# A change to a kernel

A Trainium2 kernel in Tile for eight cores. Each change is traced through the code before it is run; then its result is given, and at the end why.

## The inputs

From the reference program:

~~~python
D_MODEL = 1024
BATCH = 1
SEQ = 1024
DEPTH = 1
ATTN_HEADS = 8
ATTN_HEAD_DIM = 64
ATTN_V_DIM = 2 * ATTN_HEAD_DIM
ATTN_WIDTH = ATTN_HEADS * 2 * ATTN_HEAD_DIM
Q_BLOCK = 128
CONV_WIDTH = 512
CONV_K = 3
POOL_WINDOWS = (2, 4, 8, 16)
POOL_GROUP = 128
POOL_WIDTH = POOL_GROUP * len(POOL_WINDOWS)
N_BRANCH = 3
D_FF = -(-8 * D_MODEL // (3 * 256)) * 256
EPS = 1e-6
OFF_Q = 0
OFF_K = OFF_Q + ATTN_WIDTH
OFF_V = OFF_K + ATTN_WIDTH
OFF_CB = OFF_V + ATTN_WIDTH
OFF_CC = OFF_CB + CONV_WIDTH
OFF_CH = OFF_CC + CONV_WIDTH
OFF_POOL = OFF_CH + CONV_WIDTH
OFF_GATE = OFF_POOL + POOL_WIDTH
IN_COLS = OFF_GATE + N_BRANCH * D_MODEL
kernel_name = "hybrid_diffattn_conv_pool_gated"
_drawn_inputs = setup_float32
def setup_float32(seed: int = 0) -> dict:
    key = jax.random.key(0)
    ks = jax.random.split(key, 24)
    f32 = jnp.float32
    nrm = lambda k, shape, fan_in: jax.random.normal(k, shape, f32) * fan_in ** -0.5
    gain = lambda k, shape: 1.0 + 0.02 * jax.random.normal(k, shape, f32)
    L, D = DEPTH, D_MODEL
    return {
        "x": jax.random.normal(ks[0], (BATCH, SEQ, D), f32),
        "g_pre_mix": gain(ks[1], (L, D)),
        "w_in": nrm(ks[2], (L, D, IN_COLS), D),
        "b_gate": 0.02 * jax.random.normal(ks[3], (L, N_BRANCH * D), f32),
        "lambda_q1": 0.1 * jax.random.normal(ks[4], (L, ATTN_HEAD_DIM), f32),
        "lambda_k1": 0.1 * jax.random.normal(ks[5], (L, ATTN_HEAD_DIM), f32),
        "lambda_q2": 0.1 * jax.random.normal(ks[6], (L, ATTN_HEAD_DIM), f32),
        "lambda_k2": 0.1 * jax.random.normal(ks[7], (L, ATTN_HEAD_DIM), f32),
        "subln_g": gain(ks[8], (L, ATTN_V_DIM)),
        "w_attn_proj": nrm(ks[9], (L, ATTN_WIDTH, D), ATTN_WIDTH),
        "conv_w": nrm(ks[10], (L, CONV_K, CONV_WIDTH), CONV_K),
        "w_conv_proj": nrm(ks[11], (L, CONV_WIDTH, D), CONV_WIDTH),
        "pool_w": nrm(ks[12], (L, len(POOL_WINDOWS), POOL_GROUP, POOL_GROUP), POOL_GROUP),
        "pool_scale": 1.0 + 0.1 * jax.random.normal(ks[13], (L, POOL_WIDTH), f32),
        "w_pool_proj": nrm(ks[14], (L, POOL_WIDTH, D), POOL_WIDTH),
        "w_out": nrm(ks[15], (L, D, D), D),
        "g_post_mix": gain(ks[16], (L, D)),
        "g_pre_ffn": gain(ks[17], (L, D)),
        "w_gate_up": nrm(ks[18], (L, D, 2 * D_FF), D),
        "w_down": nrm(ks[19], (L, D_FF, D), D_FF),
        "g_post_ffn": gain(ks[20], (L, D)),
    }
def setup_float32(seed=0):
    import zlib
    import numpy as np
    out = dict(_drawn_inputs(seed))
    spreads = {}
    factors = {'b_gate': 8.0,
     'lambda_k1': 4.161,
     'lambda_q2': 4.429,
     'subln_g': 6.254,
     'g_post_mix': 3.472,
     'g_pre_ffn': 3.462,
     'g_post_ffn': 18.538,
     'pool_scale': 2.692}
    for name, (base, spread) in spreads.items():
        noise = np.random.default_rng([zlib.crc32(name.encode()), seed]).standard_normal(out[name].shape)
        drawn = base * np.exp(spread * noise) if base else spread * noise
        out[name] = __import__('jax').numpy.asarray(drawn.astype(out[name].dtype))
    for name, factor in factors.items():
        out[name] = (out[name] * factor).astype(out[name].dtype)
    return out
def setup_inputs():
    return {k: jnp.asarray(v).astype(jnp.bfloat16) for k, v in setup_float32(0).items()}
~~~

## The kernel

This version passes the check below. Parts that the changes do not touch are left out, as marked.

~~~python
import numpy as np
from concourse import mybir
import concourse.bass as bass
from concourse.libnrt import PhysicalAddress, get_dma_mask_from_physical, logical_to_physical_core_id
BF = mybir.dt.bfloat16
F32 = mybir.dt.float32
AF = mybir.ActivationFunctionType
ALU = mybir.AluOpType
AX = mybir.AxisListType
ET = mybir.EngineType
G8 = [list(range(8))]
EPS = 1e-6
NEG = -30000.0
OFF_Q, OFF_K, OFF_V = 0, 1024, 2048
OFF_CB, OFF_CC, OFF_CH, OFF_POOL, OFF_GATE = 3072, 3584, 4096, 4608, 5120
DFF = 2816
KB = 1024
PIECES = ((0, 384), (384, 256), (640, 256), (896, 128))
def input_shard_spec():
    return {}
def _bands():
    bf = mybir.dt.np(BF)
    t = np.zeros((8, 128, 8, 128), np.float64)
    a = np.arange(128)
    dist = a[None, :] - a[:, None]
    for r in range(8):
        w = 2 ** (r // 2 + 1)
# ... lines 28 to 32 left out
        t[r, :, 5] = (dist + 128 < w) / w
        first = ((dist >= 0) & (dist < w)) / np.minimum(a + 1, w)[None, :] - (dist == 0)
        t[r, :, 6] = first.astype(bf).astype(np.float64)
        t[r, :, 7] = first - t[r, :, 6]
    return t.astype(bf)
def kernel(tc, ins, outs):
    nc = tc.nc
    out = outs[0]
    sync, act, dve, pool, pe = nc.sync, nc.scalar, nc.vector, nc.gpsimd, nc.tensor
    btab = nc.inline_tensor(_bands(), name="band_table")
    w_in = ins["w_in"][0]
    x_in = ins["x"][0]
    pid = sync.partition_id()
    with (
        tc.sbuf_pool(name="big", bufs=1) as big,
        tc.sbuf_pool(name="mix", bufs=1) as mix,
        tc.sbuf_pool(name="con", bufs=1) as con,
        tc.sbuf_pool(name="tmp", bufs=2) as tmp,
        tc.psum_pool(name="ps", bufs=1) as psp,
        tc.manual_schedule(),
    ):
        def bt(shape, dt, name, off):
            return big.tile(shape, dt, name=name, offset=off)
        def mt(shape, dt, name, off, **kw):
            return mix.tile(shape, dt, name=name, offset=off, **kw)
        def ps1(shape=(128, 512), dt=F32):
            return psp.tile(list(shape), dt, name="b1", tag="b1", bufs=4)
        def pso(dt=F32):
            return ps1((128, 128), dt)[:]
        def ps2():
            return psp.tile([128, 1024], F32, name="b2", tag="b2", bufs=2)
        xsh = [bt([128, 4, 1024], BF, f"xs{h}", 8 * h * KB) for h in range(2)]
        xs = lambda i: xsh[i // 4][:, i % 4, :]
        xT = bt([128, 8, 1024], BF, "xT", 16 * KB)
        wi = bt([128, 8, 1024], BF, "wi", 32 * KB)
        wap = bt([128, 8, 1024], BF, "wap", 48 * KB)
        wcp = bt([128, 4, 1024], BF, "wcp", 64 * KB)
        wpp = bt([128, 4, 1024], BF, "wpp", 72 * KB)
        wo = bt([128, 8, 1024], BF, "wo", 80 * KB)
        guf = [bt([128, 8, 2, 512], BF, f"gu{b}", (96 + 16 * b) * KB) for b in range(3)]
        T = 144
        def ld_x(i):
            sync.dma_start(out=xs(i), in_=x_in[i * 128:(i + 1) * 128, :])
        def ld_w(dst0, n, src0, mul):
            sync.dma_start(
                out=wi[:, :, dst0:dst0 + n],
                in_=w_in[:, bass.ds(pid * mul + src0, n)].rearrange("(k p) n -> p k n", p=128),
            )
        quad = con.tile([128, 128], F32, name="quad")
        rows = con.tile([32, 128], BF, name="rows")
        R_GPRE, R_GFFN, R_PSC, R_BG, R_SUB, R_LAM = 0, 8, 16, 20, 23, 24
        zero = con.tile([128, 128], BF, name="zero")
        dve.memset(zero[:], 0.0)
        pool.memset(rows[:], 0.0)
        ident = con.tile([128, 128], BF, name="ident")
        maskn = con.tile([128, 128], BF, name="maskn")
        pool.memset(ident[:], 0.0)
        pool.affine_select(out=ident[:], in_=ident[:], compare_op=ALU.not_equal, fill=1.0,
                           base=0, pattern=[[-1, 128]], channel_multiplier=1)
        ones = con.tile([128, 128], F32, name="ones")
        pool.memset(ones[:], 1.0)
        pool.memset(maskn[:], 0.0)
        pool.affine_select(out=maskn[:], in_=maskn[:], compare_op=ALU.is_ge, fill=NEG,
                           base=0, pattern=[[-1, 128]], channel_multiplier=1)
        mhalf = con.tile([128, 1], F32, name="mhalf")
        pool.memset(mhalf[:], -0.5)
        epst = con.tile([128, 1], F32, name="epst")
        pool.memset(epst[:], EPS)
        pool.memset(quad[:], 0.0)
        for k in range(-3, 4):
            pool.affine_select(out=quad[:], in_=quad[:], compare_op=ALU.not_equal, fill=1.0,
                               base=32 * k, pattern=[[-1, 128]], channel_multiplier=1)
        identS = con.tile([128, 128], BF, name="identS")
        maskS = con.tile([128, 128], BF, name="maskS")
        pool.memset(identS[:], 0.0)
        pool.memset(maskS[:], 0.0)
        for k in (64, -64):
            pool.affine_select(out=identS[:], in_=identS[:], compare_op=ALU.not_equal, fill=1.0,
                               base=k, pattern=[[-1, 128]], channel_multiplier=1)
        for h in range(2):
            r = slice(64 * h, 64 * h + 64)
            pool.affine_select(out=maskS[r, :], in_=maskS[r, :], compare_op=ALU.is_ge, fill=NEG,
                               base=0 if h else 64, pattern=[[-1, 128]], channel_multiplier=1)
        def row(r, src, n=1, w=128):
            sync.dma_start(out=rows[r:r + n, 0:w], in_=src)
        vec = lambda nm: ins[nm][0].rearrange("(c p) -> c p", p=128)
        ld_x(0)
        row(R_GPRE, vec("g_pre_mix"), 8)
        for i in range(1, 4):
            ld_x(i)
        ld_w(0, 128, OFF_Q, 128)
        ld_w(128, 128, OFF_K, 128)
        row(R_SUB, ins["subln_g"][0:1, :])
        row(R_BG, ins["b_gate"][0].rearrange("(c p) -> c p", p=1024)[:, bass.ds(pid * 128, 128)], 3)
        ld_w(256, 128, OFF_V, 128)
        row(R_LAM, ins["lambda_q1"][0:1, :], 1, 64)
        row(R_LAM + 1, ins["lambda_k1"][0:1, :], 1, 64)
        ld_x(4)
        row(R_LAM + 2, ins["lambda_q2"][0:1, :], 1, 64)
        row(R_LAM + 3, ins["lambda_k2"][0:1, :], 1, 64)
        ld_x(5)
        row(R_PSC, vec("pool_scale"), 4)
        row(R_GFFN, vec("g_pre_ffn"), 8)
        ld_x(6)
        ld_w(384, 64, OFF_CB, 64)
        ld_w(448, 64, OFF_POOL, 64)
        ld_w(512, 64, OFF_CC, 64)
        ld_w(576, 64, OFF_CH, 64)
        ld_x(7)
        cwb = con.tile([128, 3, 64], BF, name="cwb")
        sync.dma_start(out=cwb[:], in_=ins["conv_w"][0:1, :, bass.ds(pid * 64, 64)].to_broadcast([128, 3, 64]))
        for b in (1, 2, 0):
            ld_w(640 + 128 * b, 128, OFF_GATE + 1024 * b, 128)
        bands = mt([128, 8, 128], BF, "bands", 23 * KB)
        sync.dma_start(out=bands[:], in_=btab[bass.ds(pid, 1), :, :, :].rearrange("o p a b -> (o p) a b"))
        xown = con.tile([128, 1024], BF, name="xown")
        gpm = con.tile([128, 1024], BF, name="gpm")
        gpf = con.tile([128, 256], BF, name="gpf")
        poolw = mt([128, 4, 128], BF, "poolw", 25 * KB)
        sync.dma_start(out=xown[:], in_=x_in[bass.ds(pid * 128, 128), :])
        sync.dma_start(out=poolw[:], in_=ins["pool_w"][0].rearrange("g c d -> c g d"))
        sync.dma_start(out=wcp[:], in_=ins["w_conv_proj"][0].rearrange("(k p) n -> p k n", p=128))
        sync.dma_start(out=wpp[:], in_=ins["w_pool_proj"][0].rearrange("(k p) n -> p k n", p=128))
        for nm_, t_ in (("w_attn_proj", wap), ("w_out", wo)):
            for hf_ in range(2):
                sync.dma_start(out=t_[:, hf_ * 4:(hf_ + 1) * 4, :],
                               in_=ins[nm_][0][hf_ * 512:(hf_ + 1) * 512, :].rearrange("(k p) n -> p k n", p=128))
        sync.dma_start(out=gpm[:], in_=ins["g_post_mix"][0:1, :].to_broadcast([128, 1024]))
        for q in range(4):
            sync.dma_start(out=gpf[q * 32:(q + 1) * 32, :], in_=ins["g_post_ffn"][0:1, q * 256:(q + 1) * 256].to_broadcast([32, 256]))
        wgu = ins["w_gate_up"][0]
        def ld_gu(t, b, us=(0, 1), ks=((0, 8),)):
            n = min(512, DFF - b * 512)
            for u in us:
                for k0, k1 in ks:
                    sync.dma_start(out=t[:, k0:k1, u, :n],
                                   in_=wgu[k0 * 128:k1 * 128, u * DFF + b * 512:u * DFF + b * 512 + n].rearrange("(k p) n -> p k n", p=128))
        ld_gu(guf[0], 0)
        def rstd_of(dst, ss):
            pool.tensor_scalar(out=dst, in0=ss, scalar1=EPS, scalar2=None, op0=ALU.add)
            pool.tensor_tensor(out=dst, in0=dst, in1=mhalf[:].to_broadcast(list(dst.shape)), op=ALU.pow)
        cols = con.tile([128, 32], F32, name="cols")
        gpre = cols[:, R_GPRE:R_GPRE + 8]
        gffn = cols[:, R_GFFN:R_GFFN + 8]
        psc = cols[:, R_PSC:R_PSC + 4]
        bgh = con.tile([128, 3], F32, name="bgh")
        subs = con.tile([128, 1], F32, name="subs")
        nlam = con.tile([128, 1], F32, name="nlam")
        gprec = con.tile([128, 8], F32, name="gprec")
        def warm(cnt, one=False):
            p = ps1() if one else ps2()
            for n in range(cnt):
                pe.matmul(p[:, 0:128], zero[:], zero[:], start=True, stop=True)
        def small_g():
            p = psp.tile([128, 2048], BF, name="b2", tag="b2", bufs=2)
            pe.transpose(p[:, 0:8], rows[0:8, :], ident[0:8, 0:8])
            dve.tensor_copy(out=gprec[:], in_=p[:, 0:8])
        lp = con.tile([64, 2], F32, name="lp")
        def small_rest():
            p = ps1((128, 32), BF)
            pe.transpose(p[:], rows[:], ident[0:32, 0:32])
            dve.tensor_copy(out=cols[:], in_=p[:])
            for j in range(2):
                pool.tensor_tensor(out=lp[:, j:j + 1], in0=cols[0:64, R_LAM + 2 * j:R_LAM + 2 * j + 1],
                                   in1=cols[0:64, R_LAM + 2 * j + 1:R_LAM + 2 * j + 2], op=ALU.mult)
        def small_lam():
            p = ps1((128, 2))
            pe.matmul(p[:], ones[0:64, :], lp[:], start=True, stop=True)
            lexp = con.tile([128, 2], F32, name="lexp")
            act.activation(out=lexp[:], in_=p[:], func=AF.Exp)
            dve.scalar_tensor_tensor(out=nlam[:], in0=lexp[:, 1:2], scalar=-0.2, in1=lexp[:, 0:1], op0=ALU.add, op1=ALU.subtract)
            dve.tensor_scalar(out=subs[:], in0=cols[:, R_SUB:R_SUB + 1], scalar1=0.8, scalar2=None, op0=ALU.mult)
            dve.tensor_scalar(out=bgh[:], in0=cols[:, R_BG:R_BG + 3], scalar1=0.5, scalar2=None, op0=ALU.mult)
        xss = con.tile([128, 8], F32, name="xss")
        xr = con.tile([128, 8], F32, name="xr")
        xs3b = con.tile([128, 1], F32, name="xs3b")
        Rb = bt([128, 512], F32, "Rb", 4 * KB)
        dg = bt([128, 8, 128], BF, "dg", 6 * KB)
        xhl = con.tile([128, 8], F32, name="xhl")
        xhb = con.tile([128, 4], BF, name="xhb")
        onesb = con.tile([128, 128], BF, name="onesb")
        pool.memset(onesb[:], 1.0)
        def junk_of(eng, w=1024):
            n = "ja" if eng is act else "jd"
            return tmp.tile([128, 1024], BF, name=n, tag=n, bufs=1)[:, :w]
        def sq(i, eng):
            junk = junk_of(eng)
            if eng is act:
                act.activation(out=junk, in_=xs(i), func=AF.Square, scale=1.0 / 32, accum_out=xss[:, i:i + 1])
            else:
                dve.scalar_tensor_tensor(out=junk, in0=xs(i), scalar=1.0 / 1024, in1=xs(i),
                                         op0=ALU.mult, op1=ALU.mult, accum_out=xss[:, i:i + 1])
        def rs4(h):
            s = slice(4 * h, 4 * h + 4)
            rstd_of(xr[:, s], xss[:, s])
        def xfirst():
            pts = [ps1((128, 1024), BF) for _ in range(4)]
            for i in range(4):
                for c in range(8):
                    pe.transpose(pts[c // 2][:, (c % 2) * 512 + i * 128:(c % 2) * 512 + (i + 1) * 128], xs(i)[:, c * 128:(c + 1) * 128], ident[:])
                if i < 3:
                    sq(i, dve if i % 2 else act)
            hv = slice(0, 512), slice(512, 1024)
            act.activation(out=junk_of(act, 512), in_=xs(3)[:, hv[0]], func=AF.Square, scale=1.0 / 32, accum_out=xss[:, 3:4])
            dve.scalar_tensor_tensor(out=junk_of(dve, 512), in0=xs(3)[:, hv[1]], scalar=1.0 / 1024, in1=xs(3)[:, hv[1]],
                                     op0=ALU.mult, op1=ALU.mult, accum_out=xs3b[:])
            pool.tensor_tensor(out=xss[:, 3:4], in0=xss[:, 3:4], in1=xs3b[:], op=ALU.add)
            rs4(0)
            for c in (0, 4, 1, 5, 2, 6, 3, 7):
                src = pts[c // 2][:, (c % 2) * 512:(c % 2) * 512 + 512]
                if c < 4:
                    dve.tensor_scalar(out=xT[:, c, 0:512], in0=src, scalar1=gprec[:, c:c + 1], scalar2=None, op0=ALU.mult)
                else:
                    act.activation(out=xT[:, c, 0:512], in_=src, func=AF.Copy, scale=gprec[:, c:c + 1])
        def rmm():
            dve.tensor_copy(out=xhb[:], in_=xr[:, 0:4])
            for i in range(4):
                dve.tensor_scalar(out=dg[:, i, :], in0=ident[:], scalar1=xr[:, i:i + 1], scalar2=None, op0=ALU.mult)
            dve.tensor_tensor(out=xhl[:, 0:4], in0=xr[:, 0:4], in1=xhb[:], op=ALU.subtract)
            for i in range(4):
                dve.tensor_scalar(out=dg[:, 4 + i, :], in0=ident[:], scalar1=xhl[:, i:i + 1], scalar2=None, op0=ALU.mult)
            p = ps1()
            for i in range(2):
                pe.matmul(p[:], onesb[:], dg[:, 4 * i:4 * i + 4, :].rearrange("p a b -> p (a b)"), start=(i == 0), stop=(i == 1))
            act.copy(out=Rb[:], in_=p[:])
        def xnorm1():
            rs4(1)
        def xscale1():
            act.activation(out=xs(7), in_=xs(7), func=AF.Copy, scale=xr[:, 7:8])
            for i in range(4, 7):
                dve.tensor_scalar(out=xs(i), in0=xs(i), scalar1=xr[:, i:i + 1], scalar2=None, op0=ALU.mult)
        def xtrans1(c0, c1):
            for c in range(c0, c1, 2):
                pt = ps1((128, 1024), BF) if c < 6 else psp.tile([128, 2048], BF, name="b2", tag="b2", bufs=2)
                for cc_ in range(2):
                    for j in range(4):
                        pe.transpose(pt[:, (4 * cc_ + j) * 128:(4 * cc_ + j + 1) * 128], xsh[1][:, j, (c + cc_) * 128:(c + cc_ + 1) * 128], ident[:])
                for cc_ in range(2):
                    d = xT[:, c + cc_, 512:1024]
                    sr = pt[:, cc_ * 512:(cc_ + 1) * 512]
                    if c % 4 == 0:
                        dve.tensor_scalar(out=d, in0=sr, scalar1=gprec[:, c + cc_:c + cc_ + 1], scalar2=None, op0=ALU.mult)
                    else:
                        act.activation(out=d, in_=sr, func=AF.Copy, scale=gprec[:, c + cc_:c + cc_ + 1])
        qT = bt([128, 1024], BF, "qT", (T + 0) * KB)
        kT = bt([128, 1024], BF, "kT", (T + 2) * KB)
        V = bt([128, 8, 128], BF, "V", (T + 4) * KB)
        def proj_T(col, h, two=False):
            p = ps2()[:, 0:512] if two else ps1()
            for n, k in enumerate((0, 4, 1, 5, 2, 6, 3, 7)):
                pe.matmul(p[:], wi[:, k, col:col + 128], xT[:, k, h * 512:(h + 1) * 512], start=(n == 0), stop=(n == 7))
            return p
        def qk(h, col, dst):
            p = proj_T(col, h)
            d = dst[:, h * 512:(h + 1) * 512]
            if h == 0:
                return lambda: dve.scalar_tensor_tensor(out=d, in0=p[:], scalar=1.0 if col else 0.125, in1=Rb[:], op0=ALU.mult, op1=ALU.mult)
            if col:
                dve.tensor_copy(out=d, in_=p[:])
            else:
                act.activation(out=d, in_=p[:], func=AF.Copy, scale=0.125)
        def v_(h):
            p = ps1()
            for j in range(4):
                s = 4 * h + j
                for k in range(8):
                    pe.matmul(p[:, j * 128:(j + 1) * 128], xT[:, k, s * 128:(s + 1) * 128], wi[:, k, 256:384],
                              start=(k == 0), stop=(k == 7))
            if h:
                act.copy(out=V[:, 4:8, :], in_=p[:].rearrange("p (a b) -> p a b", a=4))
                return
            def evac():
                for j in range(4):
                    act.activation(out=V[:, j, :], in_=p[:, j * 128:(j + 1) * 128], func=AF.Copy, scale=xr[:, j:j + 1])
            return evac
        GP = bt([128, 8, 128], BF, "GP", 0)
        Uc = bt([128, 8, 64], F32, "Uc", 2 * KB)
        UW = bt([128, 3, 8, 64], BF, "UW", 8 * KB)
        cps = bt([128, 8, 128], BF, "cps", 11 * KB)
        ucs = []
        def uc():
            for f in ucs:
                f()
            ucs.clear()
        def cp(h, b, two=False, late=False):
            p = ps2()[:, 0:512] if two else ps1()
            for j in range(2):
                s = 4 * h + 2 * b + j
                for k in range(8):
                    pe.matmul(p[:, j * 256:(j + 1) * 256], xT[:, k, s * 128:(s + 1) * 128], wi[:, k, 384:640],
                              start=(k == 0), stop=(k == 7))
            hc = tmp.tile([128, 2, 64], F32, name="hc")
            s0 = 4 * h + 2 * b
            pv = p[:].rearrange("p (a b) -> p a b", a=2)
            if h:
                act.copy(out=GP[:, s0:s0 + 2, :], in_=pv[:, :, 0:128])
                act.copy(out=hc[:], in_=pv[:, :, 192:256])
                dve.tensor_tensor(out=Uc[:, s0:s0 + 2, :], in0=pv[:, :, 128:192], in1=hc[:], op=ALU.mult)
            else:
                for j in range(2):
                    r = xr[:, s0 + j:s0 + j + 1]
                    act.activation(out=GP[:, s0 + j, :], in_=pv[:, j, 0:128], func=AF.Copy, scale=r)
                    act.activation(out=hc[:, j, :], in_=pv[:, j, 192:256], func=AF.Copy, scale=r)
                def umul():
                    for j in range(2):
                        r = xr[:, s0 + j:s0 + j + 1]
                        dve.scalar_tensor_tensor(out=Uc[:, s0 + j, :], in0=pv[:, j, 128:192], scalar=r, in1=hc[:, j, :],
                                                 op0=ALU.mult, op1=ALU.mult)
                ucs.append(umul)
                if not late:
                    uc()
        def taps(*js):
            for j in js:
                pool.tensor_tensor(out=UW[:, j], in0=Uc[:], in1=cwb[:, j:j + 1, :].to_broadcast([128, 8, 64]), op=ALU.mult)
        def convpool(mid):
            f = lambda t: t.rearrange("p a b -> p (a b)")
            p = ps1()
            pe.matmul(p[:, 0:64], bands[:, 6, :], GP[:, 0, 64:128], start=True, stop=False)
            pe.matmul(p[:, 0:64], bands[:, 7, :], GP[:, 0, 64:128], start=False, stop=True)
            p3 = p[:].rearrange("p (a b) -> p a b", a=8)
            pe.matmul(p3[:, 1:8, :], bands[:, 4, :], GP[:, 1:8, 64:128], start=True, stop=False)
            pe.matmul(p3[:, 1:8, :], bands[:, 5, :], GP[:, 0:7, 64:128], start=False, stop=True)
            act.copy(out=cps[:, :, 64:128], in_=p3)
            mid()
            p = ps1()
            pe.matmul(p[:], bands[:, 0, :], f(UW[:, 1]), start=True, stop=False)
            pe.matmul(p[:], bands[:, 1, :], f(UW[:, 0]), start=False, stop=False)
            pe.matmul(p[:, 64:], bands[:, 2, :], f(UW[:, 1, 0:7]), start=False, stop=False)
            pe.matmul(p[:, 64:], bands[:, 3, :], f(UW[:, 0, 0:7]), start=False, stop=False)
            pe.matmul(p[:], ident[:], f(UW[:, 2]), start=False, stop=True)
            dve.tensor_tensor(out=cps[:, :, 0:64], in0=p[:].rearrange("p (a b) -> p a b", a=8), in1=GP[:, :, 0:64], op=ALU.mult)
        ats = bt([128, 8, 128], BF, "ats", (T + 14) * KB)
        atr = mt([128, 8, 128], BF, "atr", 13 * KB)
        cpr = mt([128, 2, 512], BF, "cpr", 15 * KB)
        gts = mt([128, 3, 8, 128], BF, "gts", 0)
        gt2 = mt([128, 8, 2, 128], BF, "gt2", 17 * KB)
        gta = mt([128, 8, 128], BF, "gta", 21 * KB)
        def gate(h, g, two=False, late=False):
            p = proj_T(640 + g * 128, h, two)
            def ev():
                t = tmp.tile([128, 512], F32, name="gt", tag="f32s", bufs=2)
                if h == 0:
                    dve.tensor_tensor(out=t[:], in0=p[:], in1=Rb[:], op=ALU.mult)
                act.activation(out=t[:], in_=p[:] if h else t[:], func=AF.Tanh, scale=0.5, bias=bgh[:, g:g + 1])
                fins.append(lambda: dve.tensor_scalar(out=gts[:, g, 4 * h:4 * h + 4, :].rearrange("p a b -> p (a b)"), in0=t[:],
                                                      scalar1=0.5, scalar2=0.5, op0=ALU.mult, op1=ALU.add))
            return ev if late else ev()
        fins = []
        def fin():
            for f in fins:
                f()
            fins.clear()
        st_ = {}
        def S(i):
            W = (i + 1) * 128
            if i < 4:
                s = ps2()
                sc = [s[:, 0:W], s[:, 512:512 + W]]
            else:
                sc = [ps2()[:, 0:W] for _ in range(2)]
            for c in range(2):
                for n0 in range(0, W, 512):
                    n = min(512, W - n0)
                    pe.matmul(sc[c][:, n0:n0 + n], qT[c * 64:(c + 1) * 64, i * 128:W], kT[c * 64:(c + 1) * 64, n0:n0 + n],
                              start=True, stop=(n0 + n < W))
            for e in range(2):
                for c in range(2):
                    r = slice(c * 64, c * 64 + 64)
                    pe.matmul(sc[c][:, i * 128:W], (identS if e else ident)[r, :], (maskS if e else maskn)[r, :], start=False, stop=(e == 1))
            nm = tmp.tile([128, 2], F32, name="nm")
            ll = tmp.tile([128, 2], F32, name="ll")
            if i < 4:
                dve.tensor_reduce(out=nm[:], in_=s[:].rearrange("p (c w) -> p c w", c=2)[:, :, 0:W], axis=AX.X, op=ALU.max, negate=True)
            Ps = []
            for c in range(2):
                if i >= 4:
                    dve.tensor_reduce(out=nm[:, c:c + 1], in_=sc[c], axis=AX.X, op=ALU.max, negate=True)
                P = big.tile([128, 1024], BF, name=f"P{c}", tag=f"P{c}", offset=(T + 6 + 4 * c) * KB, bufs=2)
                act.activation(out=P[:, :W], in_=sc[c], func=AF.Exp, bias=nm[:, c:c + 1], accum_out=ll[:, c:c + 1])
                Ps.append(P)
            st_[i] = (Ps, ll)
        def DD(i):
            Ps, ll = st_[i]
            W = (i + 1) * 128
            rr = tmp.tile([128, 1], F32, name="rr")
            dve.reciprocal(out=rr[:], in_=ll[:, 1:2])
            cf = tmp.tile([128, 1], F32, name="cf")
            dve.tensor_scalar(out=cf[:], in0=ll[:, 0:1], scalar1=rr[:], scalar2=nlam[:], op0=ALU.mult, op1=ALU.mult)
            dve.scalar_tensor_tensor(out=Ps[0][:, :W], in0=Ps[1][:, :W], scalar=cf[:], in1=Ps[0][:, :W], op0=ALU.mult, op1=ALU.add)
            le = tmp.tile([128, 1], F32, name="le", tag="le", bufs=4)
            pool.tensor_scalar(out=le[:], in0=ll[:, 0:1], scalar1=ll[:, 0:1], scalar2=EPS, op0=ALU.mult, op1=ALU.mult)
            st_[i] = (Ps[0], le)
        def PT(i):
            Pd, le = st_[i]
            PTt = mix.tile([128, 8, 128], BF, name="PT", tag="PT", offset=6 * KB, bufs=2)
            st_[i] = (PTt, le)
            p = ps1((128, 1024), BF)
            for j in range(i + 1):
                pe.transpose(p[:, j * 128:(j + 1) * 128], Pd[:, j * 128:(j + 1) * 128], ident[:])
            d = PTt[:].rearrange("p a b -> p (a b)")
            W = (i + 1) * 128
            if i in (2, 5):
                act.copy(out=d[:, :W], in_=p[:, :W])
            else:
                dve.tensor_copy(out=d[:, :W], in_=p[:, :W])
        def PV(i):
            PTt, le = st_[i]
            o = pso()
            for j in range(i + 1):
                pe.matmul(o, PTt[:, j, :], V[:, j, :], start=(j == 0), stop=(j == i))
            oj = tmp.tile([128, 128], F32, name="oj")
            oc = tmp.tile([128, 128], F32, name="oc")
            dve.tensor_copy(out=oc[:], in_=o)
            os_ = tmp.tile([128, 1], F32, name="os")
            orr = tmp.tile([128, 1], F32, name="orr")
            act.activation(out=oj[:], in_=oc[:], func=AF.Square, scale=float(128 ** -0.5), accum_out=os_[:])
            pool.tensor_tensor(out=orr[:], in0=os_[:], in1=le[:], op=ALU.add)
            pool.tensor_tensor(out=orr[:], in0=orr[:], in1=mhalf[:], op=ALU.pow)
            st_[i] = (oc[:], orr)
        def yn(i):
            o, orr = st_[i]
            y = tmp.tile([128, 128], BF, name="y")
            dve.tensor_scalar(out=y[:], in0=o, scalar1=orr[:], scalar2=None, op0=ALU.mult)
            st_[i] = y
        def Y(i):
            yt = pso(BF)
            pe.transpose(yt, st_[i][:], ident[:])
            act.activation(out=ats[:, i, :], in_=yt, func=AF.Copy, scale=subs[:])
        st = con.tile([128, 16], F32, name="st")
        cc2 = mt([128, 4, 128], BF, "cc2", 10 * KB)
        pp2 = mt([128, 4, 128], BF, "pp2", 11 * KB)
        pq = mt([128, 4, 128], BF, "pq", 12 * KB)
        v3 = lambda t: t.rearrange("p (a b) -> p a b", b=128)
        m1 = mt([128, 1024], F32, "m1", 23 * KB)
        m2 = mt([128, 1024], F32, "m2", 0)
        mT = mt([128, 8, 128], BF, "mT", 4 * KB)
        def projD(wt, yt, nk, use, two=False, hs=(0, 1)):
            for h in hs:
                p = ps2()[:, 0:512] if two else ps1()
                for d in range(4):
                    for k in range(nk):
                        pe.matmul(p[:, d * 128:(d + 1) * 128], wt[:, k, (4 * h + d) * 128:(4 * h + d + 1) * 128], yt[:, k, :],
                                  start=(k == 0), stop=(k == nk - 1))
                use(h, p)
        def cptrans_a():
            for dst, lo in ((pp2, 64), (cc2, 0)):
                p = ps1((128, 512), BF)
                for j in range(4):
                    pe.transpose(p[:, j * 128:(j + 1) * 128], cpr[:, lo // 64, j * 128:(j + 1) * 128], ident[:])
                if lo:
                    act.copy(out=dst[:].rearrange("p a b -> p (a b)"), in_=p[:])
                else:
                    dve.tensor_copy(out=dst[:].rearrange("p a b -> p (a b)"), in_=p[:])
        def cptrans_b():
            p = ps1()
            for g in range(4):
                pe.matmul(p[:, g * 128:(g + 1) * 128], poolw[:, g, :], pp2[:, g, :], start=True, stop=True)
            dve.tensor_tensor(out=pq[:], in0=v3(p[:]), in1=psc.rearrange("p (a o) -> p a o", o=1).to_broadcast([128, 4, 128]), op=ALU.mult)
        def cproj(h, two=False):
            lates = []
            def use(h, p):
                late = lambda: mul(h, p)
                lates.append(late) if two else late()
            def mul(h, p):
                dve.tensor_tensor(out=v3(m1[:])[:, 4 * h:4 * h + 4], in0=v3(p[:]), in1=gt2[:, 4 * h:4 + 4 * h, 0, :], op=ALU.mult)
            projD(wcp, cc2, 4, use, two, hs=(h,))
            return lates[0] if two else None
        def pproj(h):
            def use(h, p):
                sl = slice(512 * h, 512 * h + 512)
                dve.tensor_tensor(out=v3(m2[:])[:, 4 * h:4 * h + 4], in0=v3(p[:]), in1=gt2[:, 4 * h:4 + 4 * h, 1, :], op=ALU.mult)
                pool.tensor_tensor(out=m1[:, sl], in0=m1[:, sl], in1=m2[:, sl], op=ALU.add)
            projD(wpp, pq, 4, use, hs=(h,))
        with tc.collective(replica_groups=G8, shared_outs=[cpr[:], atr[:], gt2[:], gta[:]], sems=4) as cc:
            warm(20)
            small_g()
            xfirst()
            fq = qk(0, 0, qT)
            rmm()
            sq(4, dve)
            sq(5, dve)
            fq()
            sq(6, act)
            qk(0, 128, kT)()
            small_rest()
            v_(0)()
            S(0); S(1); sq(7, dve); small_lam(); xnorm1(); DD(0); DD(1)
            cp(0, 0, late=True); xscale1(); cp(0, 1, True, late=True); PT(0); uc(); PT(1); xtrans1(0, 4); PV(0)
            xtrans1(4, 8); S(2); PV(1); yn(0); DD(2); qk(1, 0, qT); Y(0)
            act.activation(out=junk_of(act), in_=xown[:], func=AF.Square, scale=1.0 / 32, accum_out=st[:, 0:1])
            S(3); yn(1); qk(1, 128, kT); PT(2); DD(3); v_(1); Y(1); PV(2)
            S(7); yn(2); cp(1, 0); PT(3); cp(1, 1); taps(1, 0); DD(7); Y(2); PV(3); taps(2)
            S(6); g = gate(0, 1, late=True); PT(7); yn(3); g(); gate(1, 1); PV(7); DD(6); Y(3); S(5); convpool(lambda: None); fin()
            inc = cc.remote_dma_broadcast_einops(cpr[:].rearrange("p t (r c) -> p t r c", r=8), cps[:].rearrange("p s (t c) -> p s t c", t=2),
                                                 remote_sem=cc.sems[0], rearrange="R p S t c -> S p t R c")
            cc.wait_inc(cc.sems[0], inc, acquire=[cpr[:]])
            act.copy(out=guf[1][0:1, 0, 0, 0:1], in_=cps[0:1, 7, 64:65])
            ld_gu(guf[1], 1)
            ld_gu(guf[2], 2, (1,), ((0, 4),))
            yn(7); PT(6); DD(5); gate(0, 2); Y(7); PV(6)
            S(4); yn(6); fin(); gate(1, 2); PT(5); DD(4); gate(0, 0); Y(6); PV(5)
            PT(4); fin()
            inc = cc.remote_dma_broadcast_einops(gt2[:], gts[:, 1:3], remote_sem=cc.sems[3], rearrange="R p g S c -> S p R g c")
            cc.wait_inc(cc.sems[3], inc, acquire=[gt2[:]])
            act.copy(out=guf[2][0:1, 4, 1, 0:1], in_=gts[0:1, 1, 0, 0:1])
            ld_gu(guf[2], 2, (1,), ((4, 8),))
            yn(5); cptrans_a(); gate(1, 0, True); PV(4); cptrans_b(); fin(); Y(5)
            lates = [cproj(0, True), cproj(1, True)]
            yn(4); Y(4)
            gul = [bt([128, 8, 2, 512 if b < 2 else 256], BF, f"gu{3 + b}", 16 * b * KB) for b in range(3)]
            act.copy(out=guf[2][0:1, 0, 0, 0:1], in_=ats[0:1, 4, 0:1])
            ld_gu(guf[2], 2, (0,))
            act.activation(out=st[:, 8:9], in_=epst[:], func=AF.Sqrt)
            inc = cc.remote_dma_broadcast_einops(atr[:], ats[:], remote_sem=cc.sems[1], rearrange="R p S c -> S p R c")
            cc.wait_inc(cc.sems[1], inc, acquire=[atr[:]])
            inc = cc.remote_dma_broadcast_einops(gta[:], gts[:, 0], remote_sem=cc.sems[2], rearrange="R p S c -> S p R c")
            cc.wait_inc(cc.sems[2], inc, acquire=[gta[:]])
            for f in lates:
                f()
# ... lines 552 to 555 left out
        gus = guf + gul
        wd = [bt([128, 4, 1024], BF, f"wd{k}", (48 + 8 * k) * KB) for k in (2, 3, 0, 1)]
        wd.append(bt([128, 4, 1024], BF, "wd4", 80 * KB))
        wd.append(bt([128, 2, 1024], BF, "wd5", 88 * KB))
        for k in range(6):
            n = 4 if k < 5 else 2
            sync.dma_start(out=wd[k][:], in_=ins["w_down"][0][k * 512:k * 512 + n * 128, :].rearrange("(k p) n -> p k n", p=128))
        def use(h, p):
            for q in range(2):
                g = slice(4 * h + 2 * q, 4 * h + 2 * q + 2)
                dve.tensor_tensor(out=v3(m2[:])[:, g], in0=v3(p)[:, 2 * q:2 * q + 2], in1=gta[:, g, :], op=ALU.mult)
            for q in range(2):
                s = slice(512 * h + 256 * q, 512 * h + 256 * q + 256)
                g = slice(4 * h + 2 * q, 4 * h + 2 * q + 2)
                dve.tensor_tensor(out=mT[:, g, :].rearrange("p a b -> p (a b)"), in0=m1[:, s], in1=m2[:, s], op=ALU.add)
        projD(wap, atr, 8, use, True, hs=(0,))
        projD(wap, atr, 8, use, True, hs=(1,))
        mg = mt([128, 1024], BF, "mg", 10 * KB)
        hT = mt([128, 8, 128], BF, "hT", 8 * KB)
        sx = con.tile([128, 3, 5], F32, name="sx")
        pool.memset(sx[:], 0.0)
        pool.memset(sx[:, 0, 0:1], EPS)
        sm = con.tile([128, 4], F32, name="sm")
        D1 = mt([128, 128], BF, "D1", 6 * KB)
# ... lines 580 to 582 left out
        NP = len(PIECES)
        wops = [None] * NP
        two = (True, False, True, True)
        def wout(n, k0=0, k1=8):
            lo, w = PIECES[n]
            if k0 == 0:
                wops[n] = ps2()[:, 0:512] if two[n] else ps1()
            for k in range(k0, k1):
                pe.matmul(wops[n][:, :w], mT[:, k, :], wo[:, k, lo:lo + w], start=(k == 0), stop=(k == 7))
        def wsq(n):
            lo, w = PIECES[n]
            act.activation(out=junk_of(act, w), in_=wops[n][:, :w], func=AF.Square, scale=1.0 / 32, accum_out=sx[:, 0, n + 1:n + 2])
        def wmg(n):
            lo, w = PIECES[n]
            dve.tensor_tensor(out=mg[:, lo:lo + w], in0=wops[n][:, :w], in1=gpm[:, lo:lo + w], op=ALU.mult)
        def wxg(n):
            lo, w = PIECES[n]
            s = slice(lo, lo + w)
            dve.scalar_tensor_tensor(out=junk_of(dve, w), in0=mg[:, s], scalar=2.0 / 1024, in1=xown[:, s], op0=ALU.mult, op1=ALU.mult,
                                     accum_out=sx[:, 2, n + 1:n + 2])
        def wsm(n):
            lo, w = PIECES[n]
            act.activation(out=junk_of(act, w), in_=mg[:, lo:lo + w], func=AF.Square, scale=1.0 / 32, accum_out=sx[:, 1, n + 1:n + 2])
# ... lines 606 to 656 left out
        def resid(n):
            g, q = n // 4, n % 4
            gs, qs = slice(g * 32, (g + 1) * 32), slice(q * 256, (q + 1) * 256)
            dve.scalar_tensor_tensor(out=xm4[q * 32:(q + 1) * 32, g, :], in0=mg[gs, qs], scalar=r1[gs], in1=xown[gs, qs], op0=ALU.mult, op1=ALU.add)
        hf = mt([128, 22, 128], BF, "hf", 17 * KB)
        for b in range(6):
# ... lines 663 to 688 left out
            t = tmp.tile([128, 512], F32, name="ft", tag="f32s", bufs=2)
# ... lines 690 to 695 left out
            t2 = tmp.tile([128, 512], F32, name="ft2", tag="f32s", bufs=2)
# ... lines 697 to 705 left out
        ss = con.tile([128, 9], F32, name="ss")
        oall = [bt([128, 8, 256], BF, f"oall{g}", (96 + 4 * g) * KB) for g in range(4)]
        oview = out[0].rearrange("(r g s) (q c) -> g q s r c", r=8, g=4, q=4)
        def norm_a(g):
            sg = ps2()
            pe.matmul(sg[:, 0:1], quad[:], ss[:, g:g + 1], start=True, stop=True)
            act.activation(out=ss[:, 5 + g:6 + g], in_=sg[:, 0:1], func=AF.Sqrt, bias=epst[:])
            dve.reciprocal(out=ss[:, 5 + g:6 + g], in_=ss[:, 5 + g:6 + g])
            dve.scalar_tensor_tensor(out=ob[:, g, :], in0=fg[:, g, :], scalar=ss[:, 5 + g:6 + g], in1=xm4[:, g, :], op0=ALU.mult, op1=ALU.add)
        def send(cc, g):
            for arm in tc.SwitchCoreId([ET.Pool, ET.SP], n=128):
                first = arm.logical - arm.logical % 8
# ... lines 718 to 723 left out
                if rank == 0:
                    cc.wait_inc(cc.sems[g], sum(bin(m).count("1") for m in masks), acquire=[oall[g][:]])
                    for q in range(4):
                        sync.dma_start(out=oview[g, q], in_=oall[g][q * 32:(q + 1) * 32, :, :])
        with tc.collective(replica_groups=G8, shared_outs=[o[:] for o in oall], sems=4) as cc:
            def down(g, p, f0, f1):
                for f in range(f0, f1):
                    for q in range(4):
                        pe.matmul(p[q * 32:(q + 1) * 32, 0:256], hf[:, f, g * 32:(g + 1) * 32],
                                  wd[f // 4][:, f % 4, q * 256:(q + 1) * 256], start=(f == 0), stop=(f == 21))
            def close(g, p):
                act.activation(out=junk_of(act, 256), in_=p[:, 0:256], func=AF.Square, scale=1.0 / 32, accum_out=ss[:, g:g + 1])
                dve.tensor_tensor(out=fg[:, g, :], in0=p[:, 0:256], in1=gpf[:], op=ALU.mult)
# ... lines 737 to 756 left out
~~~

## The check

Each version is built for the chip and then run in the instruction-level simulator with its race detector on. The run must end, and the outputs must be finite and agree with the reference within bounds. A version can fail by a data race, a semaphore race, a deadlock, NaN or inf, wrong values, a read of memory that it has not written, or a refusal by the build. The simulator fills memory that was never written with NaN and refuses most reads of bytes that still belong to an earlier tile. Tile gives a tile its slot at its first write; tiles of one tag take their slots in the order in which the code first writes them, while other ready work may be reordered; a deadlock over slots is found when the kernel is built. The race detector takes semaphore waits and drains, with what follows from them, as order. Queue order serves between TensorE's matmuls and transposes, except in the row-tile case below; on another engine it does not order a compute instruction's write after an earlier compute instruction's read, whatever the distance. It also counts as data races, when nothing orders them, two engines on one PSUM bank and 32-partition quadrant, reads included; two matmuls from different row tiles of one tiling mode into one bank and quadrant; and two Pool instructions in which different Q7 cores both read or both write the same 16 partitions, the cores being counted from each operand's start partition. A wait on an engine's compute instruction covers its earlier compute instructions. Most reads of SBUF or PSUM bytes last written under another tensor's name are refused, padding included.

## Change 1, to the kernel above

~~~diff
--- before.py
+++ after.py
@@ -61,9 +61,14 @@
             return ps1((128, 128), dt)[:]
         def ps2():
             return psp.tile([128, 1024], F32, name="b2", tag="b2", bufs=2)
-        xsh = [bt([128, 4, 1024], BF, f"xs{h}", 8 * h * KB) for h in range(2)]
-        xs = lambda i: xsh[i // 4][:, i % 4, :]
-        xT = bt([128, 8, 1024], BF, "xT", 16 * KB)
+        x0 = bt([128, 4, 1024], BF, "xs0", 0)
+        xs = lambda i: x0[:, i, :]
+        xT = bt([128, 8, 512], BF, "xT", 16 * KB)
+        xg = bt([128, 8, 4, 128], BF, "xg", 8 * KB)
+        xo2 = bt([128, 1024], BF, "xo2", 24 * KB)
+        xm2 = bt([128, 4, 128], BF, "xm2", 26 * KB)
+        xTm = lambda k, h: xg[:, k // 4 * 4:k // 4 * 4 + 4, k % 4, :] if h else xT[:, k, :]
+        xTl = lambda k, s: xg[:, s - 4 + k // 4 * 4, k % 4, :] if s > 3 else xT[:, k, s * 128:(s + 1) * 128]
         wi = bt([128, 8, 1024], BF, "wi", 32 * KB)
         wap = bt([128, 8, 1024], BF, "wap", 48 * KB)
         wcp = bt([128, 4, 1024], BF, "wcp", 64 * KB)
@@ -80,7 +85,7 @@
             )
         quad = con.tile([128, 128], F32, name="quad")
         rows = con.tile([32, 128], BF, name="rows")
-        R_GPRE, R_GFFN, R_PSC, R_BG, R_SUB, R_LAM = 0, 8, 16, 20, 23, 24
+        R_GPRE, R_GFFN, R_PSC, R_BG, R_SUB, R_LAM, R_GPRE2 = 0, 8, 16, 20, 23, 24, 28
         zero = con.tile([128, 128], BF, name="zero")
         dve.memset(zero[:], 0.0)
         pool.memset(rows[:], 0.0)
@@ -120,25 +125,25 @@
         row(R_GPRE, vec("g_pre_mix"), 8)
         for i in range(1, 4):
             ld_x(i)
+        row(R_GPRE2, ins["g_pre_mix"][0].rearrange("(c p) -> c p", p=128)[bass.ds((pid // 4) * 4, 4), :], 4)
         ld_w(0, 128, OFF_Q, 128)
-        ld_w(128, 128, OFF_K, 128)
+        for e in range(2):
+            sync.dma_start(out=xo2[:, e * 512:(e + 1) * 512],
+                           in_=x_in[bass.ds((pid % 4) * 128 + 512, 128), bass.ds((pid // 4) * 512 if e == 0 else 512 - (pid // 4) * 512, 512)])
         row(R_SUB, ins["subln_g"][0:1, :])
         row(R_BG, ins["b_gate"][0].rearrange("(c p) -> c p", p=1024)[:, bass.ds(pid * 128, 128)], 3)
-        ld_w(256, 128, OFF_V, 128)
+        ld_w(128, 128, OFF_K, 128)
         row(R_LAM, ins["lambda_q1"][0:1, :], 1, 64)
         row(R_LAM + 1, ins["lambda_k1"][0:1, :], 1, 64)
-        ld_x(4)
         row(R_LAM + 2, ins["lambda_q2"][0:1, :], 1, 64)
         row(R_LAM + 3, ins["lambda_k2"][0:1, :], 1, 64)
-        ld_x(5)
         row(R_PSC, vec("pool_scale"), 4)
         row(R_GFFN, vec("g_pre_ffn"), 8)
-        ld_x(6)
+        ld_w(256, 128, OFF_V, 128)
         ld_w(384, 64, OFF_CB, 64)
         ld_w(448, 64, OFF_POOL, 64)
         ld_w(512, 64, OFF_CC, 64)
         ld_w(576, 64, OFF_CH, 64)
-        ld_x(7)
         cwb = con.tile([128, 3, 64], BF, name="cwb")
         sync.dma_start(out=cwb[:], in_=ins["conv_w"][0:1, :, bass.ds(pid * 64, 64)].to_broadcast([128, 3, 64]))
         for b in (1, 2, 0):
@@ -255,32 +260,29 @@
             for i in range(2):
                 pe.matmul(p[:], onesb[:], dg[:, 4 * i:4 * i + 4, :].rearrange("p a b -> p (a b)"), start=(i == 0), stop=(i == 1))
             act.copy(out=Rb[:], in_=p[:])
-        def xnorm1():
-            rs4(1)
-        def xscale1():
-            act.activation(out=xs(7), in_=xs(7), func=AF.Copy, scale=xr[:, 7:8])
-            for i in range(4, 7):
-                dve.tensor_scalar(out=xs(i), in0=xs(i), scalar1=xr[:, i:i + 1], scalar2=None, op0=ALU.mult)
-        def xtrans1(c0, c1):
-            for c in range(c0, c1, 2):
-                pt = ps1((128, 1024), BF) if c < 6 else psp.tile([128, 2048], BF, name="b2", tag="b2", bufs=2)
-                for cc_ in range(2):
-                    for j in range(4):
-                        pe.transpose(pt[:, (4 * cc_ + j) * 128:(4 * cc_ + j + 1) * 128], xsh[1][:, j, (c + cc_) * 128:(c + cc_ + 1) * 128], ident[:])
-                for cc_ in range(2):
-                    d = xT[:, c + cc_, 512:1024]
-                    sr = pt[:, cc_ * 512:(cc_ + 1) * 512]
-                    if c % 4 == 0:
-                        dve.tensor_scalar(out=d, in0=sr, scalar1=gprec[:, c + cc_:c + cc_ + 1], scalar2=None, op0=ALU.mult)
-                    else:
-                        act.activation(out=d, in_=sr, func=AF.Copy, scale=gprec[:, c + cc_:c + cc_ + 1])
+        so = con.tile([128, 2], F32, name="so")
+        def xo_norm():
+            dve.scalar_tensor_tensor(out=junk_of(dve), in0=xo2[:], scalar=1.0 / 1024, in1=xo2[:],
+                                     op0=ALU.mult, op1=ALU.mult, accum_out=so[:, 0:1])
+            pool.tensor_scalar(out=so[:, 1:2], in0=so[:, 0:1], scalar1=EPS, scalar2=None, op0=ALU.add)
+            pool.tensor_tensor(out=so[:, 1:2], in0=so[:, 1:2], in1=mhalf[:], op=ALU.pow)
+            dve.tensor_scalar(out=xo2[:, 0:512], in0=xo2[:, 0:512], scalar1=so[:, 1:2], scalar2=None, op0=ALU.mult)
+        def xo_send():
+            pt = psp.tile([128, 2048], BF, name="b2", tag="b2", bufs=2)
+            for c in range(4):
+                pe.transpose(pt[:, c * 128:(c + 1) * 128], xo2[:, c * 128:(c + 1) * 128], ident[:])
+            dve.tensor_tensor(out=xm2[:], in0=pt[:, 0:512].rearrange("p (a b) -> p a b", a=4), op=ALU.mult,
+                              in1=cols[:, R_GPRE2:R_GPRE2 + 4].rearrange("p (a o) -> p a o", o=1).to_broadcast([128, 4, 128]))
+            inc = cc.remote_dma_broadcast_einops(xg[:].rearrange("p r c n -> p r (c n)"), xm2[:].rearrange("p c n -> p (c n)"),
+                                                 remote_sem=cc.sems[4], repeat="R p f -> S p R f")
+            cc.wait_inc(cc.sems[4], inc, acquire=[xg[:]])
         qT = bt([128, 1024], BF, "qT", (T + 0) * KB)
         kT = bt([128, 1024], BF, "kT", (T + 2) * KB)
         V = bt([128, 8, 128], BF, "V", (T + 4) * KB)
         def proj_T(col, h, two=False):
             p = ps2()[:, 0:512] if two else ps1()
             for n, k in enumerate((0, 4, 1, 5, 2, 6, 3, 7)):
-                pe.matmul(p[:], wi[:, k, col:col + 128], xT[:, k, h * 512:(h + 1) * 512], start=(n == 0), stop=(n == 7))
+                pe.matmul(p[:].rearrange("p (r a) -> p r a", r=4) if h else p[:], wi[:, k, col:col + 128], xTm(k, h), start=(n == 0), stop=(n == 7))
             return p
         def qk(h, col, dst):
             p = proj_T(col, h)
@@ -296,7 +298,7 @@
             for j in range(4):
                 s = 4 * h + j
                 for k in range(8):
-                    pe.matmul(p[:, j * 128:(j + 1) * 128], xT[:, k, s * 128:(s + 1) * 128], wi[:, k, 256:384],
+                    pe.matmul(p[:, j * 128:(j + 1) * 128], xTl(k, s), wi[:, k, 256:384],
                               start=(k == 0), stop=(k == 7))
             if h:
                 act.copy(out=V[:, 4:8, :], in_=p[:].rearrange("p (a b) -> p a b", a=4))
@@ -307,8 +309,8 @@
             return evac
         GP = bt([128, 8, 128], BF, "GP", 0)
         Uc = bt([128, 8, 64], F32, "Uc", 2 * KB)
-        UW = bt([128, 3, 8, 64], BF, "UW", 8 * KB)
-        cps = bt([128, 8, 128], BF, "cps", 11 * KB)
+        UW = bt([128, 3, 8, 64], BF, "UW", 24 * KB)
+        cps = bt([128, 8, 128], BF, "cps", 28 * KB)
         ucs = []
         def uc():
             for f in ucs:
@@ -319,7 +321,7 @@
             for j in range(2):
                 s = 4 * h + 2 * b + j
                 for k in range(8):
-                    pe.matmul(p[:, j * 256:(j + 1) * 256], xT[:, k, s * 128:(s + 1) * 128], wi[:, k, 384:640],
+                    pe.matmul(p[:, j * 256:(j + 1) * 256], xTl(k, s), wi[:, k, 384:640],
                               start=(k == 0), stop=(k == 7))
             hc = tmp.tile([128, 2, 64], F32, name="hc")
             s0 = 4 * h + 2 * b
@@ -503,24 +505,24 @@
                 dve.tensor_tensor(out=v3(m2[:])[:, 4 * h:4 * h + 4], in0=v3(p[:]), in1=gt2[:, 4 * h:4 + 4 * h, 1, :], op=ALU.mult)
                 pool.tensor_tensor(out=m1[:, sl], in0=m1[:, sl], in1=m2[:, sl], op=ALU.add)
             projD(wpp, pq, 4, use, hs=(h,))
-        with tc.collective(replica_groups=G8, shared_outs=[cpr[:], atr[:], gt2[:], gta[:]], sems=4) as cc:
+        with tc.collective(replica_groups=G8, shared_outs=[xg[:], cpr[:], atr[:], gt2[:], gta[:]], sems=5) as cc:
             warm(20)
             small_g()
             xfirst()
             fq = qk(0, 0, qT)
+            xo_norm()
+            fk = qk(0, 128, kT)
+            small_rest()
             rmm()
-            sq(4, dve)
-            sq(5, dve)
+            xo_send()
             fq()
-            sq(6, act)
-            qk(0, 128, kT)()
-            small_rest()
+            fk()
             v_(0)()
-            S(0); S(1); sq(7, dve); small_lam(); xnorm1(); DD(0); DD(1)
-            cp(0, 0, late=True); xscale1(); cp(0, 1, True, late=True); PT(0); uc(); PT(1); xtrans1(0, 4); PV(0)
-            xtrans1(4, 8); S(2); PV(1); yn(0); DD(2); qk(1, 0, qT); Y(0)
+            S(0); S(1); small_lam(); DD(0); DD(1)
+            cp(0, 0, late=True); PT(0); S(2); cp(0, 1, True, late=True); uc(); PT(1); PV(0)
+            DD(2); S(3); PV(1); yn(0); PT(2); DD(3); qk(1, 0, qT); Y(0)
             act.activation(out=junk_of(act), in_=xown[:], func=AF.Square, scale=1.0 / 32, accum_out=st[:, 0:1])
-            S(3); yn(1); qk(1, 128, kT); PT(2); DD(3); v_(1); Y(1); PV(2)
+            yn(1); qk(1, 128, kT); v_(1); Y(1); PV(2)
             S(7); yn(2); cp(1, 0); PT(3); cp(1, 1); taps(1, 0); DD(7); Y(2); PV(3); taps(2)
             S(6); g = gate(0, 1, late=True); PT(7); yn(3); g(); gate(1, 1); PV(7); DD(6); Y(3); S(5); convpool(lambda: None); fin()
             inc = cc.remote_dma_broadcast_einops(cpr[:].rearrange("p t (r c) -> p t r c", r=8), cps[:].rearrange("p s (t c) -> p s t c", t=2),
~~~

### Trace

1. Hunks in order.
- xs1 disappears: x0 holds 0–8 KB of `big`, xg [128,8,4,128] BF 8–16, xT shrinks to 16–24, xo2 takes 24–26, xm2 26–27. Two index lambdas are added.
- `R_GPRE2`=28 is added to `rows`.
- DMAs: gpre rows 28..31 and two halves of xo2 by pid are added; ld_x(4..7) go; K and V weights move later.
- xnorm1, xscale1 and xtrans1 give way to `so`, xo_norm and xo_send (one b2 tile, sems[4]).
- proj_T, v_ and cp read through the lambdas.
- UW moves to 24 KB, cps to 28 KB.
- The collective gets xg in shared_outs and `sems=5`; the schedule up to v_(1) is reordered.

2. Layout in bytes. xg is 8·4·128·2 = 8192, xT 8·512·2 = 8192, xo2 2048, xm2 1024, UW 3072 (24–27 KB), cps 2048 (28–30 KB). wi still starts at 32 KB. Rb (4–6 KB), dg (6–8 KB), GP and Uc overlay x0 as they overlaid xs0. Nothing local is written at 8–16 KB before xg, so an early remote write hits no earlier tile.

3. Does each core send the right piece? For pid 0, rows start at 512 and e=0 takes columns 0..511, e=1 takes 512..1023. For pid 5, rows start at 1·128+512 = 640, e=0 takes columns 512..1023 and e=1 takes 512−512 = 0. For pid 7, rows are 896..1023, the last of SEQ. All accesses stay inside 1024×1024. The sum of squares covers both halves, so it is the full-row mean; only `xo2[:, 0:512]` is scaled and transposed.

4. Gains: `rows[28:32]` takes chunks (pid//4)·4 to +3, written after the Pool memset of rows. R_LAM occupies 24..27, so no row is shared. small_rest transposes all 32 rows into cols, and `cols[:, R_GPRE2:R_GPRE2 + 4]` is exactly columns 28..31. small_rest stands before xo_send in code, so the multiply has its writer.

5. Receiver indices. Slot r of xg holds core r's chunks. `xTm(k,1)` for k=0 reads r=0..3, chunk 0: rows 512..1023, channels 0..127. For k=5 it reads r=4..7, chunk 1: channel block 4+1 = 5. For k=7, r=4..7, chunk 3. `xTl(5,6)` reads r = 6−4+4 = 6, chunk 1: core 6 has rows (6%4)·128+512 = 768, block s=6. Both are right. The moving operand is [128,4,128], 512 columns, and the output view "p (r a)" is 512 fp32, one bank.

6. Do any reads of the old layout remain? xT columns past 511 were read only through proj_T, v_ and cp, all changed. xr columns 4..7 were used only in xscale1; the h=0 branches use `xr[:, j:j+1]` with j<4 and s0+j<4. That closes in the printed code.

7. Engine rules for xo_norm and xo_send. The square sum is a DVE instruction on SBUF with accum_out; Pool adds EPS and raises to mhalf on SBUF only, so no GpSimd operand is in PSUM, which the Trainium skill's PSUM page forbids. The DVE multiply has one PSUM tensor input (pt, BF) and one SBUF input (cols), within that page's limit of one PSUM tensor input. pt columns 0..511 in BF are 1 KB, one bank, all four blocks written before the read. The in-place scaling waits on so[:,1:2], which Pool derives from the earlier DVE read, so that read and the write are ordered.

8. The broadcast: source "p f" with f=512, destination "p r (c n)" with 8 by 512, pattern "R p f -> S p R f". Sizes agree. The call uses `repeat=` where others use `rearrange=`, since every receiver S gets the same data; no S axis stands in the source. sems[4] exists with `sems=5` and no other call uses it, so no other increment can meet its wait. `acquire=[xg[:]]` stands before qk(1,·), v_(1) and cp(1,·), the first xg readers. `cc` inside xo_send is resolved at its call inside the with block.

9. Could taps overwrite xm2 while it is being sent? UW at 24–27 KB covers xo2 and xm2. The incoming wait alone proves only that others' data arrived. But xm2 is a tracked operand of the remote DMA, and Tile orders overlapping tiles by release after all accessors; taps also stand after cp(1,1). Tile generates the wait for the broadcast's completion before such reuse.

10. b1 with four slots after xfirst: fq 0, fk 1, small_rest 2, rmm 3; then v_(0), small_lam, cp(0,0), PT(0), PT(1), PV(0), PV(1), each on a slot that has come free. fq() and fk() read before slots 0 and 1 return; uc() stands before PV(1), so cp(0,0)'s deferred read is done. fk needs Rb; rmm's matmul uses slot 3, needing neither fq nor fk to evacuate. No cycle.

11. b2 with two slots: warm, small_g, xo_send, S(0), S(1), S(2), cp(0,1), S(3). cp(0,1) takes S(1)'s slot, freed by its Exp; S(3) takes S(2)'s slot. P0/P1: S(2) reuses S(0)'s slot after PT(0), S(3) reuses S(1)'s after PT(1), S(7) reuses S(2)'s after PT(2). In each case the reader is written first. ll: DD(0) and DD(1) precede S(2) and S(3). PT: PV(0) and PV(1) precede PT(2) and PT(3). oc, y and hc keep their order; le reaches its fifth tile at DD(7), after PV(0).

12. Cross-engine order near xo_send: DVE runs xo_norm, the small_rest copy, the rmm diagonals, the xm2 multiply, fq, fk. PE runs fq, fk, small_rest, rmm, xo_send. Of the other's items, each waits only on earlier ones. Every core sends before it needs xg, so the exchange cannot close a cycle of cores.

13. Later overlays: gul's 0–16 KB piece now covers xg, last read by gate(1,0), written before gul; 16–32 KB covers xT, UW and cps, whose readers also precede. The gul loads themselves are in lines left out (552–555); the printed lines show no later xg access. `_bands` and `send` are untouched.

14. Weighing: no fault was traced. The riskiest new access is the matmul read of xg bytes written by eight cores, closed by `cc.wait_inc(cc.sems[4], inc, acquire=[xg[:]])`. Remaining doubt lies in the `repeat=` form and in reuse of a shared output's bytes by gul. The forecast is a pass.

Verdict before the run: it passes the check (chance of passing: 76 in 100).

### Result

The version passed the check.

## Why change 1 passed

A near version deadlocked:

~~~text
concourse.bass_interp.DeadlockException: Deadlock detected!
Tile UW_255 (needed by I-765, InstTensorTensor from kernel.py::348) is waiting for a slot of tag 'offset=8192 bytes=3072 bufs=1 align_bytes=32' of pool 'big' (bufs=1); live tiles on the bytes of that tag's free slots: xg_115.
If tiles on the same bytes must be live at the same time, give one of them other bytes, for example with offset= or a larger ring window.
Core 0, ins I-766, InstTensorTensor from kernel.py::348 deadlocked waiting for instruction I-765, InstTensorTensor from kernel.py::348 to start in instruction I-766
[cut]
~~~

From that version to this one:

~~~diff
--- before.py
+++ after.py
@@ -310,6 +310,6 @@
         GP = bt([128, 8, 128], BF, "GP", 0)
         Uc = bt([128, 8, 64], F32, "Uc", 2 * KB)
-        UW = bt([128, 3, 8, 64], BF, "UW", 8 * KB)
-        cps = bt([128, 8, 128], BF, "cps", 11 * KB)
+        UW = bt([128, 3, 8, 64], BF, "UW", 24 * KB)
+        cps = bt([128, 8, 128], BF, "cps", 28 * KB)
         ucs = []
         def uc():
~~~

The change keeps bytes 8–16 KB of `big` alive much longer. Before it, xs1 lay there and its last readers were `xtrans1(4, 8)`, ahead of `taps(1, 0)`, so UW at 8 KB was safe. Now xg lies there, read through `xTm` and `xTl` until `gate(1, 0, True)`, well after the taps and `convpool`.

The near version left UW at 8 KB. Its message gives the rule: UW_255 waits for the slot at offset 8192 while xg_115 is live on those bytes. The first write of UW is the Pool multiply in `taps(1, 0)`: the message's I-765 is a TensorTensor, and no other printed line writes UW. That write needs xg released; release needs `gate(1, 2)` and `gate(1, 0, True)`. In the written PE order these stand behind the `convpool` matmuls, which read `f(UW[:, 1])`. The rest of the cycle is read from the code; the printed message names the tile, the slot, the live tile and two TensorTensors of one line, not the gates.

The passing lines put UW at 24 KB (24–27) and cps at 28 KB (28–30). Under UW lie xo2 and xm2, whose last users are the transposes and the broadcast in `xo_send`, written long before the taps; nothing printed holds 28–30 KB then. cps at 11 KB also lay on xg; moving UW alone is not run.

On a chip. No chip run of this version is shown, and a pass in the simulator leaves that open.

The trace in hindsight. The forecast was right, but step 9, which decides it, asked only whether UW's new place at 24 KB is free. No step says why UW and cps had to leave 8 and 11 KB: xg outlives the taps.

One step has a false phrase. Step 6: "xr columns 4..7 were used only in xscale1"; `rs4(1)` in the removed `xnorm1` also wrote and reread them. The conclusion stands, since both are gone.

The slot counts of step 11 recount correctly, as do the indices of step 5. Step 13 rested partly on left-out lines. The pass settles, for the checker, the `repeat=` form and gul's reuse of xg's bytes.

To carry over. When a change replaces a tile at a fixed offset with one that is read until later, list every tile placed on the same bytes and first written after the new tile, and check that the new tile's last reader does not itself wait for that first write, through data or behind work queued ahead of it on its engine.
